# A change to a kernel

A Trainium2 kernel in Tile for eight cores. Each change is traced through the code before it is run; then its result is given, and at the end why.

## The inputs

From the reference program:

~~~python
D_MODEL = 1024
BATCH = 1
SEQ = 512
DEPTH = 2
CHUNK = 64
N_MEM = 256
HEAD_DIM = 64
A_HEADS = 6
A_WIDTH = A_HEADS * HEAD_DIM
A_DECAY_LORA = 32
A_ICLR_LORA = 32
A_VRES_LORA = 32
A_GATE_LORA = 64
A_GN_EPS = 64e-5
A_PROJ = 3 * A_WIDTH + A_DECAY_LORA + A_ICLR_LORA + A_GATE_LORA
B_HEADS = 6
B_WIDTH = B_HEADS * HEAD_DIM
B_PREV_CHUNKS = 8
B_BAND = (B_PREV_CHUNKS + 1) * CHUNK
REL_MAX = 256
N_REL = CHUNK - 1 + REL_MAX + 1
C_GROUPS = 4
C_GROUP_DIM = 64
C_WIDTH = C_GROUPS * C_GROUP_DIM
POOL_WINDOWS = (2, 4, 8, 16)
MIX_WIDTH = A_WIDTH + B_WIDTH + C_WIDTH
IN_PROJ = A_PROJ + 3 * B_WIDTH + C_WIDTH
X_HEADS = 4
X_HEAD_DIM = D_MODEL // X_HEADS
D_FF = 2816
RMS_EPS = 1e-6
NEG_INF = -1e30
kernel_name = "hybrid_rwkv7_chunkattn_pool_macaron"
~~~

The reference program's inputs, by name, type and shape, before any split over the cores:

~~~text
x: bfloat16 [1, 512, 1024]
mem: bfloat16 [1, 256, 1024]
norm_ffn1: bfloat16 [2, 1024]
ffn1_wi: bfloat16 [2, 1024, 5632]
ffn1_wo: bfloat16 [2, 2816, 1024]
norm_mix: bfloat16 [2, 1024]
w_in: bfloat16 [2, 1024, 2688]
w_out: bfloat16 [2, 1024, 1024]
a_mu: bfloat16 [2, 1280]
a_w0: bfloat16 [2, 384]
a_w_up: bfloat16 [2, 32, 384]
a_a0: bfloat16 [2, 384]
a_a_up: bfloat16 [2, 32, 384]
a_g_up: bfloat16 [2, 64, 384]
a_k_k: bfloat16 [2, 384]
a_k_a: bfloat16 [2, 384]
a_r_k: bfloat16 [2, 6, 64]
a_gn_g: bfloat16 [2, 384]
a_gn_b: bfloat16 [2, 384]
a_v0: bfloat16 [1, 384]
a_v_down: bfloat16 [1, 384, 32]
a_v_up: bfloat16 [1, 32, 384]
b_q_gain: bfloat16 [2, 64]
b_k_gain: bfloat16 [2, 64]
b_rel_bias: bfloat16 [2, 6, 320]
c_pool_w: bfloat16 [2, 4, 64, 64]
c_pool_scale: bfloat16 [2, 256]
norm_cross: bfloat16 [2, 1024]
norm_mem: bfloat16 [2, 1024]
x_wq: bfloat16 [2, 1024, 1024]
x_wkv: bfloat16 [2, 1024, 2048]
x_wo: bfloat16 [2, 1024, 1024]
x_q_gain: bfloat16 [2, 256]
x_k_gain: bfloat16 [2, 256]
norm_ffn2: bfloat16 [2, 1024]
ffn2_wi: bfloat16 [2, 1024, 5632]
ffn2_wo: bfloat16 [2, 2816, 1024]
~~~

## The kernel

This version passes the check below. Parts that the changes do not touch are left out, as marked.

~~~python
import numpy as np
import ml_dtypes
import concourse.bass as bass
from concourse import mybir
from concourse.kernels.custom_comms import mesh
BF = mybir.dt.bfloat16
H = mybir.dt.float16
FR = mybir.dt.float32r
F32 = mybir.dt.float32
I32 = mybir.dt.int32
ALU = mybir.AluOpType
ACT = mybir.ActivationFunctionType
AX = mybir.AxisListType.X
G8 = [list(range(8))]
W8 = ("core_a", "core_b", "hbm")
L, D, T, DFF = 2, 1024, 512, 2816
HT = 256
FS = DFF // 8
FJ = [(0, 128), (128, 128), (256, 96)]
EPS = 1e-6
GN_EPS = 64e-5
EM = float(np.exp(-0.5))
CS = 2.0 ** -5
def input_shard_spec():
    return {
        "ffn1_wo": (None, None, W8),
        "ffn2_wo": (None, None, W8),
        "w_out": (None, None, W8),
        "x_wo": (None, None, W8),
        "norm_mix": (None, W8),
        "norm_cross": (None, W8),
        "norm_ffn2": (None, W8),
        "x_wq": (None, None, ("core_a", "core_b")),
    }
def _consts():
# ... lines 36 to 40 left out
    c["ones"] = np.ones((128, 128))
    c["istack"] = np.concatenate([(p % 64) == np.arange(64)[None, :], np.zeros((128, 64))], axis=1)
    c["shift"] = (p == f - 1) * 1.0 - (p == f)
    c["carry"] = (p == 127) & (f == 0)
# ... lines 45 to 54 left out
    names = list(c)
    arr = np.concatenate([np.asarray(c[n], np.float32) for n in names], axis=1)
    return names, arr.astype(ml_dtypes.bfloat16)
def _bands():
    i = np.arange(128)
    p, f = i[:, None], i[None, :]
    out = np.zeros((2, 128, 6, 128), np.float32)
    for c, wins in enumerate(((2, 4), (8, 16))):
        for g, win in enumerate(wins):
            inw = (p <= f) & (p > f - win)
            cnt = np.minimum(f + 1, win).astype(np.float32)
            out[c, :, 3 * g + 0] = inw / cnt - (p == f)
            out[c, :, 3 * g + 1] = inw / float(win) - (p == f)
            out[c, :, 3 * g + 2] = ((p - 128) > (f - win)) / float(win)
    return out.reshape(2, 128, 768).astype(np.float16)
def _relsel():
    x = np.arange(640)
    idx = np.clip(511 - x, -63, 256) + 63
    j = np.zeros((384, 640), np.float32)
    j[idx, x] = 1.0
    return j.astype(ml_dtypes.bfloat16)
def kernel(tc, ins, outs):
    nc = tc.nc
    V, S, G, PE, SY = nc.vector, nc.scalar, nc.gpsimd, nc.tensor, nc.sync
    pid = nc.s_assert_within(SY.snap(SY.partition_id()), 0, 7, skip_runtime_bounds_check_because='core index is in 0..7')
    s6 = nc.s_assert_within(SY.snap((pid + 2) >> 3), 0, 1, skip_runtime_bounds_check_because='core index is in 0..7')
    s7 = nc.s_assert_within(SY.snap((pid + 1) >> 3), 0, 1, skip_runtime_bounds_check_because='core index is in 0..7')
    hd = nc.s_assert_within(SY.snap(pid - s6 - s7), 0, 5, skip_runtime_bounds_check_because='core index is in 0..7')
    vcol = nc.s_assert_within(SY.snap(pid * 64 + s6 * 1280 + s7 * 64), 0, 2688 - 64 - 768, skip_runtime_bounds_check_because='core index is in 0..7')
    acol = nc.s_assert_within(SY.snap(pid * 64 + s6 * 64 + s7 * 64), 0, 2688 - 64 - 2048, skip_runtime_bounds_check_because='core index is in 0..7')
    cn, carr = _consts()
    cdram = nc.inline_tensor(carr, name="k_consts")
# ... lines 87 to 97 left out
    erev = nc.dram_tensor("k_erev", [L, 640], BF)
    import contextlib
    es = contextlib.ExitStack()
    with es:
# ... lines 102 to 104 left out
        rx = es.enter_context(tc.sbuf_pool(name="rx", bufs=7))
        wk = es.enter_context(tc.sbuf_pool(name="wk", bufs=2))
        w3 = es.enter_context(tc.sbuf_pool(name="w3", bufs=4))
        w1 = es.enter_context(tc.sbuf_pool(name="w1", bufs=1))
# ... lines 109 to 111 left out
        def P(shape, dt, tag):
            return cp.tile(shape, dt, name=tag, tag=tag)
        ONE = set("mvg mvT mvd mdv nhd fsg oxb oot xsq xpr nst nhf nhl xqT nsq mk2 mt1 mav mkr fth mkn mbo myc mpts selL".split())
        def W(shape, dt, tag):
            return (w1 if tag in ONE else wk).tile(shape, dt, name=tag, tag=tag)
        def W3(shape, tag):
            return w3.tile(shape, FR, name=tag, tag=tag)
        def RX(shape, tag, dt=H):
            return rx.tile(shape, dt, name=tag, tag="rx")
        def W1(shape, tag, dt=H, name=None):
            return w1.tile(shape, dt, name=name or tag, tag=tag)
        def ps(pool, shape, dt=F32, tag="t"):
            return pool.tile(shape, dt, name=f"ps_{tag}", tag=tag)
        def acc():
            return ps(pacc, [128, 512], F32, "acc")
        def sm(shape=(128, 512), dt=F32):
            t = ps(psm, [128, 512] if dt == F32 else [128, 1024], dt, "sm" if dt == F32 else "sm")
            return t
        def rw():
            return ps(prw, [128, 512], F32, "rw")
        NF = cn.index("tot") + 1
# ... lines 133 to 137 left out
        S.dma_start(out=con[:], in_=cdram[:, NF * 128:])
        S.dma_start(out=grow[24:32, :], in_=ins["norm_ffn1"][0].rearrange("(k p) -> k p", p=128))
        conr = P([128, NF * 128], FR, "conr")
        CR = {n: conr[:, i * 128:(i + 1) * 128] for i, n in enumerate(cn[:NF])}
        C = {n: con[:, i * 128:(i + 1) * 128] for i, n in enumerate(cn[NF:])}
# ... lines 143 to 146 left out
        onesR = CR["ones"]
        istackR = CR["istack"][:, 0:64]
        identH = P([128, 128], H, "identH")
        V.tensor_copy(out=identH[:], in_=ident)
# ... lines 151 to 153 left out
        S.dma_start(out=grow[8:24, :], in_=ins["norm_mem"].rearrange("l (k p) -> (l k) p", p=128))
        seln = P([128, 4], F32, "seln")
# ... lines 156 to 158 left out
        def wtile(key, shape):
            nm = key[0].replace("ffn1", "ffn").replace("ffn2", "ffn")
            pool, tag = (wp, nm) if nm in ("ffn_wi", "ffn_wo") else \
                (cp, nm)
            wt[key] = pool.tile(shape, BF, name="w_" + "_".join(map(str, key)), tag="w_" + tag)
            return wt[key]
        def q(fn):
            pend.append(fn)
        def dma(out, in_):
            return SY.dma_start(out=out, in_=in_)
        def load_wi(l, nm):
            t = wtile((nm + "_wi", l), [128, 8, 2 * FS])
            src = ins[nm + "_wi"][l].rearrange("(k p) f -> p k f", p=128)
            for k in range(0, 8, 4):
                for c in (0, 1):
                    q(lambda k=k, c=c: dma(t[:, k:k + 4, c * FS:(c + 1) * FS],
                                           src[:, k:k + 4, bass.ds(pid * FS + c * DFF, FS)]))
        def load_wo(l, nm):
            t = wtile((nm + "_wo", l), [128, 8, 3, 128])
            src = ins[nm + "_wo"][l].rearrange("(r h) c -> r (h c)", h=FS)
            for z in (0, 4):
                q(lambda z=z: dma(t[:, z:z + 4, 0:2, :].rearrange("p r j c -> p r (j c)"),
                                  src[z:z + 4, 0:256 * 128].rearrange("r (p x) -> p r x", x=256)))
            q(lambda: dma(t[0:96, :, 2, :], src[:, 256 * 128:].rearrange("r (p x) -> p r x", x=128)))
        def load_mix(l):
            t = wtile(("win", l), [128, 8, 512])
            src = ins["w_in"][l].rearrange("(k p) f -> p k f", p=128)
            cols = [(0, 64 * pid, 64), (64, 64 * pid + 384, 64),
                    (128, vcol + 768, 64), (192, 1152, 128),
                    (320, 64 * pid + 1280, 64), (384, 64 * pid + 1664, 64),
                    (448, acol + 2048, 64)]
            for o, c, n in cols:
                if isinstance(c, int):
                    q(lambda o=o, c=c, n=n: dma(t[:, :, o:o + n], src[:, :, c:c + n]))
                else:
                    q(lambda o=o, c=c, n=n: dma(t[:, :, o:o + n], src[:, :, bass.ds(c, n)]))
        def load_wout(l):
            t = wtile(("wout", l), [128, 8, 128])
            s = ins["w_out"][l]
            q(lambda: dma(t[0:64, 0:6, :], s[0:384].rearrange("(h p) c -> p h c", p=64)))
            q(lambda: dma(t[64:128, 0:6, :], s[384:768].rearrange("(h p) c -> p h c", p=64)))
            q(lambda: dma(t[:, 6:8, :], s[768:1024].rearrange("(h p) c -> p h c", p=128)))
        def load_kv(l):
            t = wtile(("xk", l), [128, 8, 256])
            src = ins["x_wkv"][l].rearrange("(k p) f -> p k f", p=128)
            q(lambda: dma(t[:], src[:, :, bass.ds((pid >> 1) * 256, 256)]))
            t2 = wtile(("xv", l), [128, 8, 128])
            q(lambda: dma(t2[:], src[:, :, bass.ds(pid * 128 + 1024, 128)]))
            t3 = wtile(("xo", l), [128, 8, 128])
            q(lambda: dma(t3[:], ins["x_wo"][l].rearrange("(k p) c -> p k c", p=128)))
        def load_q(l):
            t = wtile(("xq", l), [128, 8, 256])
            q(lambda: dma(t[:], ins["x_wq"][l].rearrange("(k p) c -> p k c", p=128)))
        plan = {}
        def place(keys):
            n = len(keys)
            for z, fn in enumerate(pend):
                plan.setdefault(keys[z * n // len(pend)], []).append(fn)
            pend.clear()
        def flush():
            for fn in pend:
                fn()
            pend.clear()
        def pump(key, inst):
            for fn in plan.pop(key, []):
                d = fn()
                tc.add_manual_dep(d.ins, inst.ins.name,
                                  mybir.DependencyInfo(mybir.DependencyClass.Sync, mybir.DependencyReason.DATA),
                                  reason="pace")
        SY.dma_start(out=grow[0:2, :], in_=ins["norm_ffn1"][:, bass.ds(pid * 128, 128)])
# ... lines 229 to 234 left out
        V.tensor_copy(out=conr[:], in_=conl[:])
        load_wo(0, "ffn1")
        flush()
        SY.dma_start(out=seln[:], in_=sdram[bass.ds(pid, 1), :, :].rearrange("o p c -> (o p) c"))
        SY.dma_start(out=lscale[:], in_=ldram[:, :])
        NV = 320 + 128 + 6 * 64 + 128
        NR = NV + 640
        row = cp.tile([2, NR], BF, name="row", tag="memT")
        def rowload(o, n, src):
            SY.dma_start(out=row[:, o:o + n], in_=src)
        mu = ins["a_mu"]
        SY.dma_start(out=row[:, 0:192].rearrange("l (c x) -> l c x", c=3),
# ... lines 247 to 284 left out
        SY.dma_start(out=relc[0:2, :, :], in_=rb[:, 0:256].rearrange("l (k p) -> k l p", p=128))
        SY.dma_start(out=relc[2:3, :, 0:64], in_=rb[:, 256:320].unsqueeze(0))
        upb, bib, pwb = {}, {}, {}
        for l in range(L):
# ... lines 289 to 294 left out
        relj = cp.tile([128, 3, 640], BF, name="relj", tag="w_xq")
        dma(relj[:], rdram.rearrange("(k p) c -> p k c", p=128))
        memt = []
        def load_mem(t):
            if t == 0:
                memt.append(RX([128, 2, 1024], "memin", BF))
            return dma(memt[0][:, t, :], ins["mem"][0, t * 128:(t + 1) * 128, :])
        load_mix(0)
        q(lambda: dma(bands[:], bdram[bass.ds(s7, 1), :, :].rearrange("o p c -> (o p) c")))
        place([("in", 0, "ffn1", h, j) for h in range(2) for j in range(3)])
        for t in range(2):
            q(lambda t=t: load_mem(t))
        load_kv(0)
        load_wout(0)
        place([("pr", 0, 0, t) for t in range(2)] + [("lp", 0, 0, t) for t in range(2)])
        for l in range(L):
            load_wi(l, "ffn2")
            load_wo(l, "ffn2")
            load_q(l)
            place([("neu", l, 0, v) for v in range(5)] + [("pr", l, 1, t) for t in range(2)])
            if l == 0:
                load_mix(1)
                place([("neu", 0, 1, v) for v in range(5)])
                load_kv(1)
                load_wout(1)
                place([("x", 0, 0), ("x", 0, 1)])
                load_wi(1, "ffn1")
                place([("in", 0, "ffn2", 1, 2)])
                load_wo(1, "ffn1")
                place([("out", 0, "ffn2", 1)])
        gps = sm(dt=BF)
        PE.transpose(gps[:, 0:32], grow[0:32, :], ident[0:32, 0:32])
        gcol = P([128, 32], F32, "gcol")
        V.tensor_copy(out=gcol[:], in_=gps[:, 0:32])
        xr = [P([128, HT], F32, f"xr{h}") for h in range(2)]
        Sx = [P([128, HT], F32, f"Sx{h}") for h in range(2)]
        sinv = [P([128, 2], F32, f"sinv{h}") for h in range(2)]
        meaner = P([8, 2], FR, "meaner")
        V.tensor_scalar(out=meaner[:], in0=onesR[0:8, 0:2].bitcast(F32), scalar1=1.0 / D, scalar2=None, op0=ALU.mult)
        isel = P([128, 128], BF, "isel")
        V.tensor_scalar(out=isel[:], in0=ident, scalar1=seln[:, 0:1], scalar2=None, op0=ALU.mult)
        vb = {}
        def prep_params(l):
            sl = W([2, 128], BF, "selL")
            V.tensor_copy(out=sl[:], in_=ident[0:2, l:l + 1].to_broadcast([2, 128]))
            t = W1([128, NR], "A4", BF, "vbt")
            tk = P([128, 704], BF, f"vb{l}")
            o = 0
            while o < NR:
                n = min(512, NR - o)
                p = sm()
                PE.matmul(p[:, 0:n], lhsT=sl[:], rhs=row[:, o:o + n], start=True, stop=True)
                S.copy(out=t[:, o:o + n], in_=p[:, 0:n])
                o += n
                yield 0.5
            V.tensor_copy(out=tk[:, 0:320], in_=t[:, 0:320])
            V.tensor_copy(out=tk[:, 320:704], in_=t[:, 448:832])
            d = {"mu": tk[:, 0:320]}
            V.tensor_scalar(out=tk[:, 128:192], in0=t[:, 128:192], scalar1=seln[:, 0:1], scalar2=None, op0=ALU.mult)
            o = 448
            for nm in ("kk", "ka", "rk", "gng", "gnb", "v0"):
# ... lines 356 to 362 left out
            pwh = P([128, 128], H, f"pwh{l}")
            V.scalar_tensor_tensor(out=pwh[:], in0=pwa[:, l, :], scalar=seln[:, 1:2], in1=t[:, o:o + 128],
                                   op0=ALU.mult, op1=ALU.mult)
            pwb[l] = pwh
# ... lines 367 to 398 left out
            G.memset(ms[64:128, 448:512], -1e30)
            SY.dma_start(out=ms[0:64, :], in_=bass.AP(e0.tensor, e0.offset, [[1, 64], [1, 512]]))
            SY.dma_start(out=ms[64:128, 0:448], in_=bass.AP(e0.tensor, e0.offset + 64, [[1, 64], [1, 448]]))
            d["mst"] = ms
            vb[l] = d
        kvx, flags = {}, set()
        stts = []
        for l in range(L):
            stts.append(None)
        def need(flag):
            while flag not in flags:
                yield None
        def exchange(out, in_, pat="R p f -> S p R f", stream=None, rearrange=False):
            f = mesh.tile_mesh_alltoall_device if rearrange else mesh.tile_mesh_allgather_device
            f(tc, out, in_, pat, replica_groups=G8, stream=stream)
        def rsq_ops(x, n, tag, np_=128, dst=None):
            out = x if dst is None else dst
            y = wk.tile([np_, n], F32, name="rsqy", tag="rsqy" + tag)
            t = wk.tile([np_, n], F32, name="rsqt", tag="rsqt" + tag)
            ops = [lambda: V.tensor_scalar(out=y[:].bitcast(I32), in0=x.bitcast(I32), scalar1=-0.5,
                                           scalar2=1597463007.0, op0=ALU.mult, op1=ALU.add)]
            for it in range(2):
                dst = out if it == 1 else y[:]
                ops.append(lambda: V.tensor_tensor(out=t[:], in0=y[:], in1=y[:], op=ALU.mult))
                ops.append(lambda: V.scalar_tensor_tensor(out=t[:], in0=t[:], scalar=-0.5, in1=x,
                                                          op0=ALU.mult, op1=ALU.mult))
                ops.append(lambda dst=dst: V.scalar_tensor_tensor(out=dst, in0=t[:], scalar=1.5, in1=y[:],
                                                                  op0=ALU.add, op1=ALU.mult))
            return ops
        def weave(a, b):
            for z in range(max(len(a), len(b))):
                if z < len(a):
                    a[z]()
                if z < len(b):
                    b[z]()
        def rsq(x, n, tag, np_=128):
            weave(rsq_ops(x, n, tag, np_), [])
        def spread(col, scalar2=None):
            dgt = W([128, 2, 128], FR, "ndg")
            V.tensor_scalar(out=dgt[:, 0, :], in0=ident, scalar1=col[:, 0:1], scalar2=None, op0=ALU.mult)
            S.activation(out=dgt[:, 1, :], in_=ident, func=ACT.Copy, scale=col[:, 1:2])
            rs = sm()
            PE.matmul(rs[:, 0:HT], lhsT=onesR, rhs=dgt[:].rearrange("p a b -> p (a b)"), start=True, stop=True)
            return rs
        def first_norm(h):
            v = W([128, 2], F32, "nxs")
            xb = xin[h]
            xs = RX([128, 2, 1024], f"xs{h}", H)
            for t in range(2):
                S.activation(out=xs[:, t, :], in_=xb[:, t, :], func=ACT.Square, accum_out=v[:, t:t + 1])
            V.tensor_scalar(out=v[:], in0=v[:], scalar1=1.0 / D, scalar2=EPS, op0=ALU.mult, op1=ALU.add)
            r = W([128, 2], F32, "nr_")
            weave(rsq_ops(v[:], 2, "n", dst=r[:]), [])
            V.tensor_scalar(out=xs[:, 0, :], in0=xb[:, 0, :], scalar1=r[:, 0:1], scalar2=None, op0=ALU.mult)
            S.activation(out=xs[:, 1, :], in_=xb[:, 1, :], func=ACT.Copy, scale=r[:, 1:2])
            ht = RX([128, 8, HT], "ht")
            for z in range(2):
                p = sm(dt=H)
# ... lines 457 to 460 left out
                if z == 0:
                    for k in range(4):
                        S.activation(out=ht[:, k, :], in_=p[:, k * HT:(k + 1) * HT], func=ACT.Copy,
                                     scale=gcol[:, 24 + k:25 + k])
                else:
                    V.tensor_tensor(out=ht[:, 4:8, :], in0=p[:].rearrange("p (k t) -> p k t", k=4),
                                    in1=gcol[:, 28:32].unsqueeze(2).to_broadcast([128, 4, HT]), op=ALU.mult)
            yield 3.0
            V.scalar_tensor_tensor(out=sinv[h][:], in0=v[:], scalar=1.0 / CS, in1=r[:], op0=ALU.mult, op1=ALU.mult)
            xp = sm(dt=BF)
            for t in range(2):
                PE.transpose(xp[:, t * 128:(t + 1) * 128], xown[:, 2 * h + t, :], ident)
            V.tensor_copy(out=xr[h][:], in_=xp[:, 0:HT])
            rs = spread(r)
            S.activation(out=Sx[h][:], in_=rs[:, 0:HT], func=ACT.Copy, scale=CS)
            return ht
        def norm_send(h, gi, kind):
            with tc.high_priority():
                hn = W([128, HT], H, "nhn")
                V.scalar_tensor_tensor(out=hn[:], in0=xr[h][:], scalar=gcol[:, gi:gi + 1], in1=Sx[h][:],
                                       op0=ALU.mult, op1=ALU.mult)
                if kind == "cross":
                    hd4 = W([128, 8, 128], H, "mE")
                    V.tensor_copy(out=hd4[:].rearrange("p (a b) f -> p a (b f)", a=4),
                                  in_=hn[:].unsqueeze(1).to_broadcast([128, 4, HT]))
                    ht = RX([128, 8, 128], "xht")
                    exchange(ht[:], hd4[:], "R p S f -> S p R f", stream=f"s{h}", rearrange=True)
                else:
                    ht = RX([128, 8, HT], "ht")
                    exchange(ht[:], hn[:], stream=f"s{h}")
                sq = W([128, HT], FR, "mbkt")
                S.activation(out=sq[:], in_=xr[h][:], func=ACT.Square)
                p = sm()
                PE.matmul(p[0:1, 0:HT], lhsT=onesR[:, 0:1], rhs=sq[:], start=True, stop=True)
                st = W([1, HT], FR, "nst")
                V.tensor_copy(out=st[:], in_=p[0:1, 0:HT])
                st8 = W([8, HT], FR, "nst8")
                exchange(st8[:], st[:], "R p f -> S (R p) f", stream=f"n{h}")
            yield 1.0
            with tc.high_priority():
                if kind == "lo":
                    hf = W([128, HT], F32, "fth")
                    V.scalar_tensor_tensor(out=hf[:], in0=xr[h][:], scalar=gcol[:, gi:gi + 1], in1=Sx[h][:],
                                           op0=ALU.mult, op1=ALU.mult)
                    hl = W([128, HT], H, "nhl")
                    V.tensor_tensor(out=hl[:], in0=hf[:], in1=hn[:], op=ALU.subtract)
                    htl = RX([128, 8, HT], "htl")
                    exchange(htl[:], hl[:], stream=f"l{h}")
            yield 3.0
            with tc.high_priority():
                pc = sm()
                for t in range(2):
                    PE.matmul(pc[:, 2 * t:2 * t + 2], lhsT=st8[:, t * 128:(t + 1) * 128], rhs=meaner[:], start=True, stop=True)
                v = W([128, 2], F32, "nxs")
                V.tensor_scalar(out=v[:], in0=pc[:, 0:4:2], scalar1=EPS, scalar2=None, op0=ALU.add)
                r = W([128, 2], F32, "nr_")
                weave(rsq_ops(v[:], 2, "n", dst=r[:]), [])
                f = W([128, 2], F32, "nf_")
                V.tensor_tensor(out=f[:], in0=r[:], in1=sinv[h][:], op=ALU.mult)
                if kind == "cross":
                    fe = W([128, 4], F32, "nfe")
                    V.tensor_tensor(out=fe[:, 0:2], in0=f[:], in1=seln[:, 2:4], op=ALU.mult)
                    V.tensor_tensor(out=fe[:, 2:3], in0=fe[:, 0:1], in1=fe[:, 1:2], op=ALU.add)
                    V.tensor_tensor(out=fe[:, 3:4], in0=fe[:, 2:3], in1=fe[:, 2:3], op=ALU.mult)
                    V.reciprocal(out=fe[:, 0:1], in_=fe[:, 3:4])
                    V.tensor_scalar(out=fe[:, 0:1], in0=fe[:, 0:1], scalar1=256 * EPS, scalar2=None, op0=ALU.mult)
                    return ht, fe
                if kind != "ffn":
                    return ht, (htl if kind == "lo" else None), f
                rs = spread(f)
                F = W([128, HT], F32, "nF")
                S.copy(out=F[:], in_=rs[:, 0:HT])
                V.scalar_tensor_tensor(out=sinv[h][:], in0=v[:], scalar=1.0 / CS, in1=r[:], op0=ALU.mult, op1=ALU.mult)
                V.scalar_tensor_tensor(out=Sx[h][:], in0=Sx[h][:], scalar=CS, in1=F[:], op0=ALU.mult, op1=ALU.mult)
            return ht, F
        def ffn_in(l, nm, h, ht, F):
            w = wt[(nm + "_wi", l)]
            hid = [RX([128, 8, HT], f"hid{j}") for j in range(3)]
            for j, (o, n) in enumerate(FJ):
                cs = slice(j, 256, 2) if j < 2 else slice(256, FS)
                pgu = acc()
                pg, pu = pgu[:, 0:HT], pgu[:, HT:2 * HT]
                for k in range(8):
                    PE.matmul(pg[0:n, 0:HT], lhsT=w[:, k, 0:FS][:, cs], rhs=ht[:, k, :], start=(k == 0), stop=(k == 7))
                for k in range(8):
                    PE.matmul(pu[0:n, 0:HT], lhsT=w[:, k, FS:2 * FS][:, cs], rhs=ht[:, k, :],
                              start=(k == 0), stop=(k == 7))
                if F is not None:
                    gt = W([128, HT], F32, "fgt")
                    V.tensor_tensor(out=gt[0:n], in0=pg[0:n, 0:HT], in1=F[0:n], op=ALU.mult)
                    gv = gt[0:n]
                else:
                    gv = pg[0:n, 0:HT]
                th = W([128, HT], F32, "fth")
                a = S.activation(out=th[0:n], in_=gv, func=ACT.Tanh, scale=0.5)
                sg = gt if F is not None else W([128, HT], F32, "fgt")
                V.scalar_tensor_tensor(out=sg[0:n], in0=th[0:n], scalar=1.0, in1=gv, op0=ALU.add, op1=ALU.mult)
                hh = W([128, HT], H, f"fhh{j}")
                V.scalar_tensor_tensor(out=hh[0:n], in0=sg[0:n], scalar=0.5 if F is None else 0.5 / CS,
                                       in1=pu[0:n, 0:HT], op0=ALU.mult, op1=ALU.mult)
                exchange(hid[j][0:n], hh[0:n, :], stream=f"h{j}{h}")
                pump(("in", l, nm, h, j), a)
                yield 1.9
            yield 3.0
            return hid
        def ffn_out(l, nm, h, hid, F):
            w = wt[(nm + "_wo", l)]
            po = acc()
            i = 0
            for j, (o, n) in enumerate(FJ):
                for r in range(8):
                    PE.matmul(po[:, 0:HT], lhsT=w[0:n, r, j, :], rhs=hid[j][0:n, r, :],
                              start=(i == 0), stop=(i == 23))
                    i += 1
            if F is None:
                a = V.scalar_tensor_tensor(out=xr[h][:], in0=po[:, 0:HT], scalar=0.5, in1=xr[h][:],
                                           op0=ALU.mult, op1=ALU.add)
            else:
                tp = W([128, HT], F32, "fgt")
                V.scalar_tensor_tensor(out=tp[:], in0=po[:, 0:HT], scalar=0.5 * CS, in1=F[:],
                                       op0=ALU.mult, op1=ALU.mult)
                a = V.tensor_tensor(out=xr[h][:], in0=tp[:], in1=xr[h][:], op=ALU.add)
            pump(("out", l, nm, h), a)
            yield 1.2
        mtl = []
        def mem_setup():
            memin = memt[0]
            v = W([128, 2], F32, "nxs")
            xs = RX([128, 2, 1024], "memx", H)
            for t in range(2):
                S.activation(out=xs[:, t, :], in_=memin[:, t, :], func=ACT.Square, accum_out=v[:, t:t + 1])
            yield 1.0
            V.tensor_scalar(out=v[:], in0=v[:], scalar1=1.0 / D, scalar2=EPS, op0=ALU.mult, op1=ALU.add)
            rsq(v[:], 2, "n")
            V.tensor_scalar(out=xs[:, 0, :], in0=memin[:, 0, :], scalar1=v[:, 0:1], scalar2=None, op0=ALU.mult)
            S.activation(out=xs[:, 1, :], in_=memin[:, 1, :], func=ACT.Copy, scale=v[:, 1:2])
            yield 1.0
            mtl.append(W1([128, 8, 256], "A4", H, "ml0"))
            mtl.append(P([128, 8, 256], H, "memT"))
            for z in range(4):
                p = sm(dt=H)
# ... lines 602 to 605 left out
                for l in range(L):
                    gc = gcol[:, 8 + 8 * l + 2 * z:10 + 8 * l + 2 * z]
                    if l == 0:
                        V.tensor_tensor(out=mtl[l][:, 2 * z:2 * z + 2, :],
                                        in0=p[:, 0:512].rearrange("p (k t) -> p k t", k=2),
                                        in1=gc.unsqueeze(2).to_broadcast([128, 2, HT]), op=ALU.mult)
                    else:
                        for k in range(2):
                            S.activation(out=mtl[l][:, 2 * z + k, :], in_=p[:, k * HT:(k + 1) * HT], func=ACT.Copy,
                                         scale=gc[:, k:k + 1])
                yield 1.0
        def mem_layer(l):
            mt = mtl[l]
            kf = w1.tile([128, 2, 256], FR, name="kf", tag="kf")
            vt = w1.tile([128, 256], H, name="vt", tag="vt")
            p = acc()
            for k in range(8):
                PE.matmul(p[:, 0:256], lhsT=wt[("xv", l)][:, k, :], rhs=mt[:, k, :], start=(k == 0), stop=(k == 7))
            S.copy(out=vt[:], in_=p[:, 0:256])
            va = RX([128, 8, 256], "va")
            exchange(va[:], vt[:], stream="mem")
            yield 2.0
            for t in range(2):
# ... lines 629 to 632 left out
                sc = w1.tile([128, 256], BF, name="ksc", tag="ksc")
                ss = W([128, 1], F32, "kss")
                S.activation(out=sc[:], in_=p[:, 0:256], func=ACT.Square, accum_out=ss[:])
                V.tensor_scalar(out=ss[:], in0=ss[:], scalar1=256 * EPS, scalar2=None, op0=ALU.add)
                rsq(ss[:], 1, "1")
                V.scalar_tensor_tensor(out=kf[:, t, :], in0=p[:, 0:256], scalar=ss[:], in1=vb[l]["gx"][:],
                                       op0=ALU.mult, op1=ALU.mult)
                yield 2.5
            kT = P([128, 2, 256], FR, "kT")
            p = sm()
            for dt_ in range(2):
                for t in range(2):
                    o = dt_ * 256 + t * 128
                    PE.matmul(p[:, o:o + 128], lhsT=kf[:, t, dt_ * 128:(dt_ + 1) * 128], rhs=identR,
                              start=True, stop=True)
            S.copy(out=kT[:], in_=p[:, 0:512].rearrange("p (a b) -> p a b", a=2))
            yield 6.0
            vp = P([128, 8, 128], H, "vp")
            for hh in range(4):
                p = acc()
                for t in range(2):
                    for dt_ in range(2):
                        PE.matmul(p[:, t * 128:(t + 1) * 128], lhsT=va[:, 2 * hh + dt_, t * 128:(t + 1) * 128],
                                  rhs=wt[("xo", l)][:, 2 * hh + dt_, :], start=(dt_ == 0), stop=(dt_ == 1))
                S.copy(out=vp[:, 2 * hh:2 * hh + 2, :], in_=p[:, 0:256].rearrange("p (a b) -> p a b", a=2))
                yield 1.0
            kvx[l] = (kT, vp)
        def cross(l, h, hf):
            ht, fe = hf
            while l not in kvx:
                yield None
            kT, vp = kvx[l]
            pq = acc()
            wq = wt[("xq", l)]
            for dt_ in range(2):
                for k in range(8):
                    PE.matmul(pq[:, dt_ * 128:(dt_ + 1) * 128], lhsT=wq[:, k, dt_ * 128:(dt_ + 1) * 128],
                              rhs=ht[:, k, :], start=(k == 0), stop=(k == 7))
            qT = W([128, 2, 128], FR, "mbkt")
            V.tensor_copy(out=qT[:], in_=pq[:, 0:256].rearrange("p (a b) -> p a b", a=2))
            sq = W([128, 2, 128], FR, "mdg")
            S.activation(out=sq[:], in_=pq[:, 0:256].rearrange("p (a b) -> p a b", a=2), func=ACT.Square)
            yield 2.2
            pss = sm()
            psc = sm()
            for dt_ in range(2):
                PE.matmul(psc[:, 0:256], lhsT=qT[:, dt_, :], rhs=kT[:, dt_, :], start=(dt_ == 0), stop=(dt_ == 1))
            for dt_ in range(2):
                PE.matmul(pss[:, 0:2], lhsT=sq[:, dt_, :], rhs=onesR[:, 0:2], start=(dt_ == 0), stop=(dt_ == 1))
            st = W([128, 4], F32, "xst")
            V.tensor_tensor(out=st[:, 0:1], in0=pss[:, 0:1], in1=fe[:, 0:1], op=ALU.add)
            rsq(st[:, 0:1], 1, "1")
            V.reduce_max(out=st[:, 1:2], in_=psc[:, 0:256], axis=AX)
            V.scalar_tensor_tensor(out=st[:, 2:3], in0=st[:, 1:2], scalar=-1.0, in1=st[:, 0:1],
                                   op0=ALU.mult, op1=ALU.mult)
            ex = W([128, 256], F32, "mbk")
            S.activation(out=ex[:], in_=psc[:, 0:256], func=ACT.Exp, scale=st[:, 0:1], bias=st[:, 2:3],
                         accum_out=st[:, 3:4])
            rd = W([128, 1], F32, "xrd")
            V.reciprocal(out=rd[:], in_=st[:, 3:4])
            pr = W([128, 256], H, "mlo")
            V.tensor_scalar(out=pr[:], in0=ex[:], scalar1=rd[:], scalar2=None, op0=ALU.mult)
            yield 3.0
            pt = sm(dt=H)
            for t in range(2):
                PE.transpose(pt[:, t * 128:(t + 1) * 128], pr[:, t * 128:(t + 1) * 128], identH)
            pT = W([128, 2, 128], H, "mpl")
            V.tensor_copy(out=pT[:], in_=pt[:, 0:256].rearrange("p (a b) -> p a b", a=2))
            pa = RX([128, 8, 2, 128], "xpa")
            exchange(pa[:].rearrange("p r a b -> p r (a b)"), pT[:].rearrange("p a b -> p (a b)"), stream=f"s{h}")
            yield 4.0
            po = acc()
            pav = pa[:].rearrange("p (h j) m t -> p h m j t", j=2)
            i = 0
            for hh in range(4):
                for t in range(2):
                    PE.matmul(po[:, 0:HT].rearrange("p (j t) -> p j t", j=2), lhsT=vp[:, 2 * hh + t, :],
                              rhs=pav[:, hh, t], start=(i == 0), stop=(i == 7))
                    i += 1
            a = V.tensor_tensor(out=xr[h][:], in0=po[:, 0:HT], in1=xr[h][:], op=ALU.add)
            pump(("x", l, h), a)
            yield 1.2
        vfirst = [P([128, 2, 64], F32, f"vfirst{h}") for h in range(2)]
        BKb = [P([128, 2, 2, 2, 64], FR, f"bkb{h}") for h in range(2)]
        for h in range(2):
            G.memset(BKb[h][:].bitcast(F32), 0.0)
        Sst = P([64, 3, 64], FR, "Sst")
        Qmh = [P([64, 2, 2, 128], FR, f"Qm{h}") for h in range(2)]
        for h in range(2):
            G.memset(Qmh[h][:].bitcast(F32), 0.0)
        def bc(ap, n):
            return ap.unsqueeze(1).to_broadcast([128, n, ap.shape[-1]])
        def mixer(l, h, ht):
            d = vb[l]
# ... lines 727 to 729 left out
            stt = stts[l]
            pr = W([128, 2, 320], FR, "mpr")
            vraw = stt["vraw"]
            kT = stt["kT"]
            qk = []
            qTs = W([64, 2, 128], F32, "mqT")
            ht, htl, fc = ht
            nr4 = W([128, 4], F32, "mnr4")
            pps = []
            for t in range(2):
                i = 2 * h + t
                pp = acc()
                pps.append(pp)
                for k in range(8):
                    PE.matmul(pp[:], lhsT=ht[:, k, t * 128:(t + 1) * 128], rhs=w[:, k, :],
                              start=(k == 0), stop=(k == 7))
                if htl is not None:
                    for k in range(8):
                        PE.matmul(pp[:, 320:448], lhsT=htl[:, k, t * 128:(t + 1) * 128], rhs=w[:, k, 320:448],
                                  start=False, stop=(k == 7), skip_group_check=True)
                pm = stt["pm"][i]
# ... lines 751 to 754 left out
            for t in range(2):
# ... lines 756 to 765 left out
                V.tensor_scalar(out=qkt[:], in0=pp[:, 320:448].rearrange("p (a b) -> p a b", a=2),
                                scalar1=fc[:, t:t + 1], scalar2=None, op0=ALU.mult)
                qk.append(qkt)
                for z in range(2):
                    k2 = W([128, 64], BF, "mk2")
# ... lines 771 to 776 left out
            def att_qk(t):
                S.activation(out=qk[t][:, 0, :], in_=qk[t][:, 0, :], func=ACT.Copy,
                             scale=nr[:, 2 + 2 * t:3 + 2 * t])
                V.scalar_tensor_tensor(out=qk[t][:, 1, :], in0=qk[t][:, 1, :], scalar=nr[:, 3 + 2 * t:4 + 2 * t],
                                       in1=d["gk"][:], op0=ALU.mult, op1=ALU.mult)
            def att_tr(t):
                i = 2 * h + t
                tp = sm()
                PE.transpose(tp[0:64, 0:128], qk[t][:, 0, :], ident32)
                PE.transpose(tp[0:64, 128:256], qk[t][:, 1, :], ident32)
                S.copy(out=qTs[:, t, :], in_=tp[0:64, 0:128])
                S.copy(out=kT[:, i * 128:(i + 1) * 128], in_=tp[0:64, 128:256])
            def att_score(t):
                i = 2 * h + t
                nk = (i + 1) * 128
                sp = rw()
                PE.matmul(sp[:, 0:nk], lhsT=qTs[:, t, :], rhs=kT[:, 0:nk], start=True, stop=False)
                PE.matmul(sp[:, 0:nk], lhsT=C["anti"], rhs=d["mst"][:, 384 - 128 * i:512], start=False, stop=True)
                ax = W([128, 2], F32, "max_")
                V.tensor_reduce(out=ax[:, 0:1], in_=sp[:, 0:nk], axis=AX, op=ALU.max, negate=True)
                pe_ = W([128, 512], H, "mpe")
                S.activation(out=pe_[:, 0:nk], in_=sp[:, 0:nk], func=ACT.Exp, bias=ax[:, 0:1],
                             accum_out=ax[:, 1:2])
                return ax, pe_
# ... lines 801 to 868 left out
            E = W([128, 2, 4, 64], F32, "mE")
# ... lines 870 to 898 left out
            X = W([128, 2, 128], FR, "mX")
# ... lines 900 to 925 left out
            NM = W([128, 2, 2, 256], FR, "mNM")
# ... lines 927 to 967 left out
            for lev in range(6):
# ... lines 969 to 984 left out
                X = Xn
# ... lines 986 to 1000 left out
            QG = W([64, 256], FR, "mQG")
# ... lines 1002 to 1087 left out
        def background():
            for l in range(L):
                yield from prep_params(l)
                flags.add(("par", l))
            yield from need(("inp", 0))
            yield from mem_setup()
            yield from mem_layer(0)
            yield from need(("ffn1", 1))
            yield from mem_layer(1)
        def half(h):
            ht = yield from first_norm(h)
            F = None
            for l in range(L):
# ... lines 1101 to 1106 left out
                if h == 0:
                    stts[l] = {"vraw": w1.tile([128, 4, 128], H, name="vraw", tag="vraw"),
                               "kT": w1.tile([64, 512], F32, name="akT", tag="akT"),
                               "pm": [w1.tile([128, 320], FR, name=f"pm{z}", tag=f"pm{z}") for z in range(4)],
# ... lines 1111 to 1134 left out
        ET = mybir.EngineType
# ... lines 1136 to 1150 left out
~~~

## The check

Each version is built for the chip and then run in the instruction-level simulator with its race detector on. The run must end, and the outputs must be finite and agree with the reference within bounds. A version can fail by a data race, a semaphore race, a deadlock, NaN or inf, wrong values, a read of memory that it has not written, or a refusal by the build. The simulator fills memory that was never written with NaN and refuses most reads of bytes that still belong to an earlier tile. Tile gives a tile its slot at its first write; tiles of one tag take their slots in the order in which the code first writes them, while other ready work may be reordered; a deadlock over slots is found when the kernel is built.

## Change 1, to the kernel above

~~~diff
--- before.py
+++ after.py
@@ -310,14 +310,17 @@
         for l in range(L):
             load_wi(l, "ffn2")
             load_wo(l, "ffn2")
-            load_q(l)
+            if l == 0:
+                load_q(l)
             place([("neu", l, 0, v) for v in range(5)] + [("pr", l, 1, t) for t in range(2)])
             if l == 0:
                 load_mix(1)
+                load_kv(1)
                 place([("neu", 0, 1, v) for v in range(5)])
-                load_kv(1)
                 load_wout(1)
-                place([("x", 0, 0), ("x", 0, 1)])
+                place([("in", 0, "ffn2", 0, 0), ("in", 0, "ffn2", 0, 1)])
+                load_q(1)
+                place([("in", 0, "ffn2", 0, 2)])
                 load_wi(1, "ffn1")
                 place([("in", 0, "ffn2", 1, 2)])
                 load_wo(1, "ffn1")
@@ -329,8 +332,6 @@
         xr = [P([128, HT], F32, f"xr{h}") for h in range(2)]
         Sx = [P([128, HT], F32, f"Sx{h}") for h in range(2)]
         sinv = [P([128, 2], F32, f"sinv{h}") for h in range(2)]
-        meaner = P([8, 2], FR, "meaner")
-        V.tensor_scalar(out=meaner[:], in0=onesR[0:8, 0:2].bitcast(F32), scalar1=1.0 / D, scalar2=None, op0=ALU.mult)
         isel = P([128, 128], BF, "isel")
         V.tensor_scalar(out=isel[:], in0=ident, scalar1=seln[:, 0:1], scalar2=None, op0=ALU.mult)
         vb = {}
@@ -411,19 +412,25 @@
         def exchange(out, in_, pat="R p f -> S p R f", stream=None, rearrange=False):
             f = mesh.tile_mesh_alltoall_device if rearrange else mesh.tile_mesh_allgather_device
             f(tc, out, in_, pat, replica_groups=G8, stream=stream)
+        RA, RB, RC = 0.375186122, -3.335647667, 5.000992932
         def rsq_ops(x, n, tag, np_=128, dst=None):
             out = x if dst is None else dst
             y = wk.tile([np_, n], F32, name="rsqy", tag="rsqy" + tag)
             t = wk.tile([np_, n], F32, name="rsqt", tag="rsqt" + tag)
+            u = wk.tile([np_, n], F32, name="rsqu", tag="rsqu" + tag)
             ops = [lambda: V.tensor_scalar(out=y[:].bitcast(I32), in0=x.bitcast(I32), scalar1=-0.5,
                                            scalar2=1597463007.0, op0=ALU.mult, op1=ALU.add)]
-            for it in range(2):
-                dst = out if it == 1 else y[:]
+            if n == 1:
+                ops.append(lambda: V.scalar_tensor_tensor(out=t[:], in0=y[:], scalar=x, in1=y[:],
+                                                          op0=ALU.mult, op1=ALU.mult))
+            else:
                 ops.append(lambda: V.tensor_tensor(out=t[:], in0=y[:], in1=y[:], op=ALU.mult))
-                ops.append(lambda: V.scalar_tensor_tensor(out=t[:], in0=t[:], scalar=-0.5, in1=x,
-                                                          op0=ALU.mult, op1=ALU.mult))
-                ops.append(lambda dst=dst: V.scalar_tensor_tensor(out=dst, in0=t[:], scalar=1.5, in1=y[:],
-                                                                  op0=ALU.add, op1=ALU.mult))
+                ops.append(lambda: V.tensor_tensor(out=t[:], in0=t[:], in1=x, op=ALU.mult))
+            ops.append(lambda: V.tensor_scalar(out=y[:], in0=y[:], scalar1=RA, scalar2=None, op0=ALU.mult))
+            ops.append(lambda: V.scalar_tensor_tensor(out=u[:], in0=t[:], scalar=RB, in1=t[:],
+                                                      op0=ALU.add, op1=ALU.mult))
+            ops.append(lambda: V.scalar_tensor_tensor(out=out, in0=u[:], scalar=RC, in1=y[:],
+                                                      op0=ALU.add, op1=ALU.mult))
             return ops
         def weave(a, b):
             for z in range(max(len(a), len(b))):
@@ -474,28 +481,33 @@
             rs = spread(r)
             S.activation(out=Sx[h][:], in_=rs[:, 0:HT], func=ACT.Copy, scale=CS)
             return ht
+        fpre = [P([128, 1], F32, f"fpre{h}") for h in range(2)]
         def norm_send(h, gi, kind):
-            with tc.high_priority():
-                hn = W([128, HT], H, "nhn")
-                V.scalar_tensor_tensor(out=hn[:], in0=xr[h][:], scalar=gcol[:, gi:gi + 1], in1=Sx[h][:],
-                                       op0=ALU.mult, op1=ALU.mult)
-                if kind == "cross":
-                    hd4 = W([128, 8, 128], H, "mE")
-                    V.tensor_copy(out=hd4[:].rearrange("p (a b) f -> p a (b f)", a=4),
-                                  in_=hn[:].unsqueeze(1).to_broadcast([128, 4, HT]))
-                    ht = RX([128, 8, 128], "xht")
-                    exchange(ht[:], hd4[:], "R p S f -> S p R f", stream=f"s{h}", rearrange=True)
-                else:
-                    ht = RX([128, 8, HT], "ht")
-                    exchange(ht[:], hn[:], stream=f"s{h}")
+            def stats(out, shape):
                 sq = W([128, HT], FR, "mbkt")
                 S.activation(out=sq[:], in_=xr[h][:], func=ACT.Square)
                 p = sm()
-                PE.matmul(p[0:1, 0:HT], lhsT=onesR[:, 0:1], rhs=sq[:], start=True, stop=True)
-                st = W([1, HT], FR, "nst")
-                V.tensor_copy(out=st[:], in_=p[0:1, 0:HT])
-                st8 = W([8, HT], FR, "nst8")
-                exchange(st8[:], st[:], "R p f -> S (R p) f", stream=f"n{h}")
+                for t in range(2):
+                    PE.matmul(p[:, 2 * t:2 * t + 2], lhsT=sq[:, t * 128:(t + 1) * 128], rhs=onesR[:, 0:2],
+                              start=True, stop=True)
+                src = p[:, 0:4:2]
+                V.tensor_copy(out=out, in_=src if shape is None else src.unsqueeze(1).to_broadcast(shape))
+            with tc.high_priority():
+                hn = W([128, HT + 4], H, "nhn")
+                V.scalar_tensor_tensor(out=hn[:, 0:HT], in0=xr[h][:], scalar=gcol[:, gi:gi + 1], in1=Sx[h][:],
+                                       op0=ALU.mult, op1=ALU.mult)
+                if kind == "cross":
+                    hd4 = W([128, 8, 130], H, "mE")
+                    V.tensor_copy(out=hd4[:, :, 0:128].rearrange("p (a b) f -> p a b f", a=4),
+                                  in_=hn[:, 0:HT].rearrange("p (b f) -> p b f", b=2).unsqueeze(1).to_broadcast(
+                                      [128, 4, 2, 128]))
+                    stats(hd4[:].bitcast(F32)[:, :, 64].rearrange("p (a b) -> p a b", a=4), [128, 4, 2])
+                    ht = RX([128, 8, 130], "xht")
+                    exchange(ht[:], hd4[:], "R p S f -> S p R f", stream=f"s{h}", rearrange=True)
+                else:
+                    stats(hn[:].bitcast(F32)[:, HT // 2:HT // 2 + 2], None)
+                    ht = RX([128, 8, HT + 4], "ht")
+                    exchange(ht[:], hn[:], stream=f"s{h}")
             yield 1.0
             with tc.high_priority():
                 if kind == "lo":
@@ -503,36 +515,39 @@
                     V.scalar_tensor_tensor(out=hf[:], in0=xr[h][:], scalar=gcol[:, gi:gi + 1], in1=Sx[h][:],
                                            op0=ALU.mult, op1=ALU.mult)
                     hl = W([128, HT], H, "nhl")
-                    V.tensor_tensor(out=hl[:], in0=hf[:], in1=hn[:], op=ALU.subtract)
+                    V.tensor_tensor(out=hl[:], in0=hf[:], in1=hn[:, 0:HT], op=ALU.subtract)
                     htl = RX([128, 8, HT], "htl")
                     exchange(htl[:], hl[:], stream=f"l{h}")
             yield 3.0
             with tc.high_priority():
-                pc = sm()
-                for t in range(2):
-                    PE.matmul(pc[:, 2 * t:2 * t + 2], lhsT=st8[:, t * 128:(t + 1) * 128], rhs=meaner[:], start=True, stop=True)
                 v = W([128, 2], F32, "nxs")
-                V.tensor_scalar(out=v[:], in0=pc[:, 0:4:2], scalar1=EPS, scalar2=None, op0=ALU.add)
+                if kind == "cross":
+                    V.reduce_sum(out=v[:, 0:1], in_=ht[:].bitcast(F32)[:, :, 64], axis=AX)
+                    V.tensor_scalar(out=v[:, 1:2], in0=v[:, 0:1], scalar1=1.0 / D, scalar2=EPS, op0=ALU.mult,
+                                    op1=ALU.add)
+                    return ht, v
+                V.reduce_sum(out=v[:], in_=ht[:].bitcast(F32)[:, :, HT // 2:HT // 2 + 2].rearrange("p r t -> p t r"),
+                             axis=AX)
+                V.tensor_scalar(out=v[:], in0=v[:], scalar1=1.0 / D, scalar2=EPS, op0=ALU.mult, op1=ALU.add)
                 r = W([128, 2], F32, "nr_")
                 weave(rsq_ops(v[:], 2, "n", dst=r[:]), [])
                 f = W([128, 2], F32, "nf_")
                 V.tensor_tensor(out=f[:], in0=r[:], in1=sinv[h][:], op=ALU.mult)
-                if kind == "cross":
-                    fe = W([128, 4], F32, "nfe")
-                    V.tensor_tensor(out=fe[:, 0:2], in0=f[:], in1=seln[:, 2:4], op=ALU.mult)
-                    V.tensor_tensor(out=fe[:, 2:3], in0=fe[:, 0:1], in1=fe[:, 1:2], op=ALU.add)
-                    V.tensor_tensor(out=fe[:, 3:4], in0=fe[:, 2:3], in1=fe[:, 2:3], op=ALU.mult)
-                    V.reciprocal(out=fe[:, 0:1], in_=fe[:, 3:4])
-                    V.tensor_scalar(out=fe[:, 0:1], in0=fe[:, 0:1], scalar1=256 * EPS, scalar2=None, op0=ALU.mult)
-                    return ht, fe
-                if kind != "ffn":
-                    return ht, (htl if kind == "lo" else None), f
-                rs = spread(f)
-                F = W([128, HT], F32, "nF")
-                S.copy(out=F[:], in_=rs[:, 0:HT])
-                V.scalar_tensor_tensor(out=sinv[h][:], in0=v[:], scalar=1.0 / CS, in1=r[:], op0=ALU.mult, op1=ALU.mult)
-                V.scalar_tensor_tensor(out=Sx[h][:], in0=Sx[h][:], scalar=CS, in1=F[:], op0=ALU.mult, op1=ALU.mult)
-            return ht, F
+                if kind == "ffn":
+                    rs = spread(f)
+                    F = W([128, HT], F32, "nF")
+                    S.copy(out=F[:], in_=rs[:, 0:HT])
+                    V.scalar_tensor_tensor(out=sinv[h][:], in0=v[:], scalar=1.0 / CS, in1=r[:], op0=ALU.mult,
+                                           op1=ALU.mult)
+                    V.scalar_tensor_tensor(out=Sx[h][:], in0=Sx[h][:], scalar=CS, in1=F[:], op0=ALU.mult, op1=ALU.mult)
+                    return ht, F
+            fe = W([128, 4], F32, "nfe")
+            V.tensor_tensor(out=fe[:, 0:2], in0=sinv[h][:], in1=seln[:, 2:4], op=ALU.mult)
+            V.tensor_tensor(out=fe[:, 2:3], in0=fe[:, 0:1], in1=fe[:, 1:2], op=ALU.add)
+            V.tensor_tensor(out=fe[:, 3:4], in0=fe[:, 2:3], in1=fe[:, 2:3], op=ALU.mult)
+            V.reciprocal(out=fe[:, 0:1], in_=fe[:, 3:4])
+            V.tensor_scalar(out=fpre[h][:], in0=fe[:, 0:1], scalar1=256 * EPS, scalar2=None, op0=ALU.mult)
+            return ht, (htl if kind == "lo" else None), f
         def ffn_in(l, nm, h, ht, F):
             w = wt[(nm + "_wi", l)]
             hid = [RX([128, 8, HT], f"hid{j}") for j in range(3)]
@@ -541,9 +556,9 @@
                 pgu = acc()
                 pg, pu = pgu[:, 0:HT], pgu[:, HT:2 * HT]
                 for k in range(8):
-                    PE.matmul(pg[0:n, 0:HT], lhsT=w[:, k, 0:FS][:, cs], rhs=ht[:, k, :], start=(k == 0), stop=(k == 7))
+                    PE.matmul(pg[0:n, 0:HT], lhsT=w[:, k, 0:FS][:, cs], rhs=ht[:, k, 0:HT], start=(k == 0), stop=(k == 7))
                 for k in range(8):
-                    PE.matmul(pu[0:n, 0:HT], lhsT=w[:, k, FS:2 * FS][:, cs], rhs=ht[:, k, :],
+                    PE.matmul(pu[0:n, 0:HT], lhsT=w[:, k, FS:2 * FS][:, cs], rhs=ht[:, k, 0:HT],
                               start=(k == 0), stop=(k == 7))
                 if F is not None:
                     gt = W([128, HT], F32, "fgt")
@@ -667,7 +682,7 @@
             for dt_ in range(2):
                 for k in range(8):
                     PE.matmul(pq[:, dt_ * 128:(dt_ + 1) * 128], lhsT=wq[:, k, dt_ * 128:(dt_ + 1) * 128],
-                              rhs=ht[:, k, :], start=(k == 0), stop=(k == 7))
+                              rhs=ht[:, k, 0:128], start=(k == 0), stop=(k == 7))
             qT = W([128, 2, 128], FR, "mbkt")
             V.tensor_copy(out=qT[:], in_=pq[:, 0:256].rearrange("p (a b) -> p a b", a=2))
             sq = W([128, 2, 128], FR, "mdg")
@@ -680,7 +695,8 @@
             for dt_ in range(2):
                 PE.matmul(pss[:, 0:2], lhsT=sq[:, dt_, :], rhs=onesR[:, 0:2], start=(dt_ == 0), stop=(dt_ == 1))
             st = W([128, 4], F32, "xst")
-            V.tensor_tensor(out=st[:, 0:1], in0=pss[:, 0:1], in1=fe[:, 0:1], op=ALU.add)
+            V.scalar_tensor_tensor(out=st[:, 0:1], in0=fe[:, 1:2], scalar=fpre[h][:], in1=pss[:, 0:1],
+                                   op0=ALU.mult, op1=ALU.add)
             rsq(st[:, 0:1], 1, "1")
             V.reduce_max(out=st[:, 1:2], in_=psc[:, 0:256], axis=AX)
             V.scalar_tensor_tensor(out=st[:, 2:3], in0=st[:, 1:2], scalar=-1.0, in1=st[:, 0:1],
~~~

### Trace

1. Hunks in order.
   - Plan: `load_q(1)` and `load_kv(1)` move earlier and `load_wout(1)` goes to other keys (tags w_xq, w_xk, w_xv, w_xo, the wout tag; the SY queue).
   - `meaner` goes.
   - `rsq_ops`: two Newton rounds become one cubic, with new tile `rsqu`.
   - `norm_send`: `stats` replaces the `n{h}` exchange. `hn` becomes [128,260], `hd4` and `xht` [128,8,130], `ht` [128,8,260]. `fpre` is new, and cross returns `v` (tag nxs).
   - `ffn_in` and `cross` slice `ht`. The start of `st` becomes a multiply-add.

2. Plan keys. For the first new `place`, `pend` holds 7 `load_mix` entries and 3 from `load_kv`, so z*5//10 gives two to each `("neu",0,1,v)`. `load_wout(1)` has 3 entries over 2 keys: z*2//3 = 0,0,1. `load_q(1)` has one entry, at `("in",0,"ffn2",0,2)`. `pump(("in", l, nm, h, j), a)` forms exactly those tuples for j = 0, 1, 2. The x keys are now unplanned, and `plan.pop(key, [])` accepts that. No load is stranded.

3. Can the xq(1) load overwrite xq(0) while `cross(0,1)` still reads it? They are separate tiles of one tag, and the slot passes on only after every accessor of xq(0), traced early or late. The first writes stay in order: relj, xq(0), xq(1).
   Could the wait close a cycle? The DMA needs the tanh of half 0's ffn2 at j=2 and the reads of `cross(0,1)`. `cross(0,1)` needs kvx[0], its own ht and xq(0), none of which needs xq(1). The first reader of xq(1) is `cross(1,0)`, traced after half 0's ffn2 of layer 0.

4. Same question for kv(1) at `neu(0,1,v)`. xk, xv and xo of layer 0 are read only in `mem_layer(0)`, in the printed lines. That work depends on mem_setup and its own exchange, not on layer 1 weights. `mem_layer(1)` waits for `need(("ffn1", 1))`, so its reads are traced after the load. The earlier position only moves the write nearer to a release that tile tracking already orders.

5. rsq arithmetic. t = y²x, u = (t+RB)t, out = (u+RC)·RA·y. At t = 1: 1 − 3.335648 + 5.000993 = 2.665345, times 0.375186 = 1.0000005. The seed is off by about 3.4%. At t = 1.0692: (1.14319 − 3.56648 + 5.00099) = 2.57770, ·0.375186 = 0.96712, ·√t 1.03402 = 1.00002. At t = 0.9324: 2.76021·0.375186 = 1.03559, ·0.96561 = 0.99998. The error is near 2.4e-5, far below the rounding of the fp16 activations.

6. rsq ordering. `t` reads y before `y = RA*y`. `out` may alias x, as in `rsq(v[:], 2, "n")`, but x is last read in forming t. With n = 1, `scalar=x` is a [128,1] fp32 pointer, which VectorE accepts. The closures capture per-call y, t, u and out, so the removed `dst=dst` default leaves no late-binding fault. The list is 5 or 6 long instead of 7, and `weave` bounds each by its length. Callers in the omitted lines are not visible.

7. `stats`. lhsT = sq[:, t*128:(t+1)*128] is [128 channels, 128 tokens] and rhs is [128,2], so p[:, 2t] holds this core's 128-channel sum with the token on the partition. Does the second `start=True` damage the first result in the same bank? The Trainium skill's PSUM page says the flag clears written-bits over the bank, not data, and neither pair accumulates later. Columns 0 and 2 are both written before `p[:, 0:4:2]` is read.

8. Placement in `hn`. 260 fp16 = 520 bytes = 130 fp32. `[:, 128:130]` covers halves 256..259; with 0:256 the whole tile is written before the allgather. Start byte 512 is fp32-aligned.
   In `hd4`, rows are 130 halves = 65 fp32, and column 64 is halves 128..129, byte 256 of a 260-byte row, again aligned. The data copy fills 0:128 of all 8 rows, with three free dims (4,2,128) on each side. `(a b)` gives row 2a+b token half b, and `src.unsqueeze(1)` also gives row 2a+b statistic b. They match.

9. Reading back. `ht.bitcast(F32)[:, :, 128:130]` rearranged p t r is [128,2,8], reduced over the 8 senders into [128,2]. Times 1/D plus EPS equals the old `meaner` result plus EPS. In cross, column 64 of 8 rows reduces to [128,1] for the tokens of this core's half, where `pss` also has tokens on partitions. Matmuls take 0:HT or 0:128 (the mixer already slices t*128), so none consumes statistic bits as fp16.
   Does moving fp32 bits as fp16 produce a NaN? A low half can carry an fp16 NaN pattern, but the exchange is asked only to move bytes and the consumer views fp32. The library code is not printed, so a finite check inside it cannot be settled here; nor can any payload rule on 260 or 520 bytes.

10. Cross epsilon. Old: 256·EPS/(r·sinv)² = 256·EPS·v/sinv². New: fpre = 256·EPS/sinv², `st = fe[:, 1:2] * fpre + pss`, the same value with fe[:,1:2] = v. Is fpre current? sinv changes only in `first_norm` and in kind "ffn"; kind "ffn" returns before the fpre lines. The mixer norm calculates fpre after any such change, and the mixer and cross leave sinv alone. `half` is partly left out, but kinds ending in `return ht, (htl...), f` serve `mixer`, whose result is unpacked in that form. fpre is written before the first cross when that order holds. The new instruction has one PSUM tensor input, `pss`.

11. Tag nxs has two buffers, and cross now holds one across yields until `st` is formed. Holders are at most one per half; the third user is `mem_setup`. A cycle needs both cross norms first written before mem_setup's `v`, with both crosses waiting on kvx[0]. `background` starts mem_setup once `("inp",0)` is set, after prep_params. The flag line is omitted, so this order is likely rather than proved. With only half 0's cross holding a slot, mem_setup takes the other and the chain proceeds. `mem_layer` uses kss, not nxs.

12. Space. The rx slot goes 4096 to 4160, ×7 = 448 bytes. mE goes 2048 to 2080, ×2 = 64. nhn adds 64, fpre 64, rsqu small. Removed: nst 1024, nst8 2048, meaner 32. The total falls. PSUM space stays as it was; one tile fewer takes a slot there, since `pc` goes.

13. Removed waits: the `n{h}` exchange carried st into st8, and both ends are gone. v now depends on `ht`, which the `s{h}` exchange writes. The hn and hd4 payloads wait for both the data writer and the statistic writer, through tile tracking of the exchanged tile. `hl` reads only `hn[:, 0:HT]`.

14. Weighing. No certain fault appears. Left possible are the nxs hold around mem_setup and an unseen limit on the exchange payload. The riskiest new access is the fp32 statistic tail inside the fp16 exchange; it is closed by `stats(hn[:].bitcast(F32)[:, HT // 2:HT // 2 + 2], None)` standing before `exchange(ht[:], hn[:], ...)` and by the same fp32 view on the receiving side. The forecast is a pass.

Verdict before the run: it passes the check (chance of passing: 79 in 100).

### Result

The version produced NaN or inf.

~~~text
concourse.bass_interp.WorkerFailure: Worker process crashed during simulation: 1 (exit code 1), 3 (exit code 1), 4 (exit code 1), 6 (exit code 1)
Worker 1 raised bass_rust.NonfiniteError: nhn_563 has 9 nan elements, 0.027043269230769232%
(The other workers' errors are in this exception's `raised`, and on stderr.)
~~~

## Trying a fix

Step 9 raised this point but left it open. Worker 1 reports 9 nan elements in `nhn_563`; 0.027043269% is 9 of 128*260 = 33280, the full fp16 payload of `exchange(ht[:], hn[:], ...)`. `stats(hn[:].bitcast(F32)[:, HT // 2:HT // 2 + 2], None)` puts 256 fp32 sums there. The low half of a sum is mantissa bits, and about one in 32 patterns, so about 8, has the all-ones exponent of fp16. The values are sound; the dtype of the transfer is wrong. The repair can move the same bytes under a dtype in which both parts are finite. An fp32 view does: a finite fp16 in the high half cannot make an all-ones fp32 exponent. The cross payload `hd4` has the same slip, so both exchanges change, at sender and receiver.

~~~diff
--- before.py
+++ after.py
@@ -504,9 +504,10 @@
                     stats(hd4[:].bitcast(F32)[:, :, 64].rearrange("p (a b) -> p a b", a=4), [128, 4, 2])
                     ht = RX([128, 8, 130], "xht")
-                    exchange(ht[:], hd4[:], "R p S f -> S p R f", stream=f"s{h}", rearrange=True)
+                    exchange(ht[:].bitcast(F32), hd4[:].bitcast(F32), "R p S f -> S p R f", stream=f"s{h}",
+                             rearrange=True)
                 else:
                     stats(hn[:].bitcast(F32)[:, HT // 2:HT // 2 + 2], None)
                     ht = RX([128, 8, HT + 4], "ht")
-                    exchange(ht[:], hn[:], stream=f"s{h}")
+                    exchange(ht[:].bitcast(F32), hn[:].bitcast(F32), stream=f"s{h}")
             yield 1.0
             with tc.high_priority():
~~~

Both payloads travel as fp32, 130 words or 8 rows of 65, finite in every word; later fp16 reads take only 0:HT or 0:128, so none meets a statistic half. Bytes, slots and streams stay as they are. The risks are an exchange that does not accept a bitcast view, and a fault behind the first one, such as the nxs hold around `mem_setup` or the omitted order of norms. These weigh less than the evident cure. Chance of passing: 80 in 100.

The patched version passed the check.

The pass bears out that the fp16 view of the exchange was the fault met, which the message shows for `hn` alone: the same bytes travel, viewed as fp32, and the tails no longer stop the run. The program does what it did before, so the patch quiets the check rather than altering a value (the patched version was not run on a chip). It gives up no part of the change and adds no order. The cross hunk was not tested alone. No other printed exchange carries an fp32 tail.

## Why change 1 failed

The rule is inferred from the message, the number formats and the pass of the patch: the finite test judges bits by the dtype of the access, not by the dtype under which they were written. Before the change each tile of a printed exchange was read under the type in which it was stored; the sums travelled as `st`, an FR tile, on their own `n{h}` stream.

On a chip the same bytes are moved and read back as fp32, so only the checker objects (not run).

The trace in hindsight. Step 9 met the cause and let it go: it granted that a low half can carry the pattern, then closed on "the exchange is asked only to move bytes". It placed any finite check inside unprinted library code, but the printed operand `hn[:]` is itself an fp16 access over raw fp32 bits. The check stated that NaN fails a version, so a count of the low halves was due there, and it makes a NaN nearly certain in each such norm. Step 14 then named this very access as the riskiest and closed it with the fp32 view at both ends, which protects the value but not the typed read between them.

The mapping in step 8, the cubic in step 5 and the plan split in step 2 recount correctly. The slot hold that step 11 left open stands unchanged in the patched version, which still has `return ht, v` with tag nxs, and it passed.

To carry over. When a change packs fp32 words into a tile that is then sent or read under a 16-bit float type, check the bit patterns of each half under that type: raw low mantissa halves read as fp16 are non-finite about once in 32.
